# Encoder layer with differential attention, pooling branch, gates and feed-forward network

A Trainium2 kernel in Tile, and a series of changes to it. Each change is traced through the code, then its result is given.

The kernel normalises 1024 rows of `x`, runs eight attention heads as a software pipeline over 64 items, and then forms the branch, output and feed-forward products. The large products are cut into quarters and computed as seven products of sums, with each fp32 operand split into a high and a low part and multiplied three times by `mm3`. While the attention loop runs, generators prepare operands in the background: `weight_digits` writes `w_dig`, `weight_sums` writes `w_sum`, `y_pair` writes `y_sets`, and `fillers` computes the gates and the pooling branch. These generators share the two `raw` slots and the single `fu` and `mx` slots, whose tiles are first written in code order. Data dependencies order the engines, and `issue_after` edges place background work behind chosen instructions of the pipeline.

## The inputs

The reference program's inputs, by name, type and shape:

~~~text
x: float32 [1, 1024, 1024]
g_mix: float32 [1, 1024]
w_in: float32 [1, 1024, 3584]
w_pool_grp: float32 [1, 4, 128, 128]
pool_scale: float32 [1, 512]
g_q: float32 [1, 64]
g_k: float32 [1, 64]
lambda_qk: float32 [1, 4, 64]
g_sub: float32 [1, 128]
w_branch_pool: float32 [1, 512, 1024]
w_branch_attn: float32 [1, 1024, 1024]
w_gate: float32 [1, 1024, 2048]
b_gate: float32 [1, 2048]
w_out: float32 [1, 1024, 1024]
g_ffn: float32 [1, 1024]
w_up: float32 [1, 1024, 4096]
w_down: float32 [1, 4096, 1024]
~~~

## The kernel

This version passes the check below. Parts that the changes do not touch are left out, as marked.

~~~python
from contextlib import ExitStack, contextmanager, nullcontext
import concourse.bass as bass
import concourse.tile as tile
from concourse import mybir
from concourse.masks import make_identity
from concourse._compat import with_exitstack
F32 = mybir.dt.float32
F32R = mybir.dt.float32r
I32 = mybir.dt.int32
AF = mybir.ActivationFunctionType
ALU = mybir.AluOpType
AX = mybir.AxisListType
PSUM = bass.MemoryType.PSUM
DRAM = bass.MemoryType.DRAM
P = 128
S = 1024
D = 1024
NT = S // P
NK = D // P
H = 8
HD = 64
POOLD = 512
WINDOWS = (2, 4, 8, 16)
EPS = 1e-6
MASKED = 1.0e30
BIG = 3.0e38
LAMBDA_INIT = 0.2
N_U, N_W, N_RAW, N_V = 11, 8, 2, 6
N_FW, N_FR, N_FO = 4, 2, 2
N_Q, N_QN = 2, 3
N_Z, N_S, N_T, N_F = 2, 2, 2, 1
N_YU = 5
N_QKVW = 8 * H
NX = [-9, -9, -9, -9, 2, 2, 3, 3]
LX = [-2, -2, -2, -2, 0, 0, 1, 1]
FU = 170
N_W1, N_W2 = 9, 16
POOL_W = (3,)
G_DIST, G_COLS = 3, 2
O = "B1 C2 H7 D4 R8 E5 F6 W-2 A0"
ORDER = [(w[0], int(w[1:])) for w in O.split()]
G_FIRST, G_Z = 9, 13
F_FROM, F_PACE, F_UNITS = 4, 0.5, 34
SUM_AT = [39, 47, 49, 51, 53, 55, 59, 61]
DIG_AT = {6: 'fu', 8: 'mx', 10: 'fu', 12: 'mx', 14: 'fu', 16: 'mx', 18: 'fu', 20: 'mx'}
DIG_AT.update({g: 'r' for g in (11, 15, 19, 23, 31, 33, 35, 37)})
Y_AT = {16 * e + 25 + (2 + e // 2) * c: (e, c) for e in range(3) for c in range(2)}
A_RAW = {
    "1": lambda d: (d, 0), "2": lambda d: (d + 4, 0), "6": lambda d: (d, 0), "5": lambda d: (d, 1),
    "3": lambda d: (d + 4, 0), "7": lambda d: (d, 1), "4": lambda d: (d + 4, 1),
}
O_TAIL = "a0 70 n0 71 n1 72 n2 40 s0 n3 73 41 s1 42 t0 s2 43 t1 s3"
A_ROOM = {"1": 1, "2": 0, "6": 1, "5": 0, "3": 1, "7": 0, "4": 1}
N_OP, N_E1, N_E2, N_R1, N_R2 = 8, 11, 6, 4, 3
@with_exitstack
def encoder_kernel(
    ctx: ExitStack,
    tc: tile.TileContext,
    x: bass.AP,
    g_mix: bass.AP,
# ... lines 61 to 76 left out
):
# ... lines 78 to 82 left out
    const = ctx.enter_context(tc.tile_pool(name="const", bufs=1))
    dram = ctx.enter_context(tc.tile_pool(name="dram", bufs=1, space=DRAM))
    ops = ctx.enter_context(ExitStack())
    wpool = ops.enter_context(tc.tile_pool(name="wpool", bufs=1))
    mix = ctx.enter_context(ExitStack())
    hp0 = [mix.enter_context(tc.tile_pool(name=f"hp0{i}", bufs=4)) for i in "ab"]
    hp1 = mix.enter_context(tc.tile_pool(name="hp1", bufs=8))
    fwpool = mix.enter_context(tc.tile_pool(name="fwpool", bufs=N_FW))
    rpool = mix.enter_context(tc.tile_pool(name="rpool", bufs=N_RAW))
    fp = mix.enter_context(tc.tile_pool(name="fp", bufs=1))
    attn = mix.enter_context(ExitStack())
    fq = attn.enter_context(tc.tile_pool(name="fq", bufs=1))
    up = attn.enter_context(tc.tile_pool(name="up", bufs=N_U))
    ps_z = mix.enter_context(tc.tile_pool(name="ps_z", bufs=N_Z, space=PSUM))
    ps_f = mix.enter_context(tc.tile_pool(name="ps_f", bufs=N_F, space=PSUM))
    def pad(pool_, n):
        pool_.tile([P, n], F32, tag=f"pad{n}", name=f"pad{n}")
    pad(fq, 32)
    hcount = [0]
    def htile(shape, dt, name, th):
        if th == 0:
            hcount[0] += 1
        return (hp1 if th else hp0[(hcount[0] - 1) // 4 % 2]).tile(shape, dt, tag="H", name=name)
    def ut(shape, dt, name):
        return up.tile(shape, dt, tag="U", name=name)
    def raw(shape, name):
        return rpool.tile(shape, F32, tag="raw", name=name)
    def f(ap):
        return ap.bitcast(F32)
    def split(hi, lo, src, lo_eng=None):
        made = nc.scalar.copy(hi, src)
        (lo_eng or nc.vector).tensor_tensor(lo, src, f(hi), op=ALU.subtract)
        return made
    def mm3(ps, lhs_hi, lhs_lo, rhs_hi, rhs_lo, first, last, more=False):
        kw = {"skip_group_check": True} if more else {}
        nc.tensor.matmul(ps, lhs_hi, rhs_hi, start=first, stop=False, **kw)
        nc.tensor.matmul(ps, lhs_hi, rhs_lo, start=False, stop=False, **kw)
        return nc.tensor.matmul(ps, lhs_lo, rhs_hi, start=False, stop=last, **kw)
    wcount = [0]
    def wt(shape, name, dt=F32R):
        wcount[0] += 1
        if wcount[0] > N_QKVW and (wcount[0] - N_QKVW - 1) % (N_W + N_FW) >= N_W:
            return fw_tile(shape, name, dt)
        return w_tile(shape, name, (wcount[0] - 1 - (N_QKVW if wcount[0] > N_QKVW else 0)) % (N_W if wcount[0] <= N_QKVW else N_W + N_FW) // 4 % 2, dt)
    def w_tile(shape, name, i, dt=F32R):
        return wpool.tile(shape, dt, tag=f"W{int(i)}", name=name, bufs=N_W // 2)
    def fw_tile(shape, name, dt=F32R):
        return fwpool.tile(shape, dt, tag="fw", name=name)
    def fo_tile(name):
        return fp.tile([P, 528], F32, tag="fo", name=name, bufs=N_FO)
    def fr_tile(shape, name):
        return fp.tile(shape, F32, tag="fr", name=name, bufs=N_FR)
    def fu_tile(name):
        return fq.tile([P, S], F32, tag="fu", name=name)
    loads = {}
    def load_rows(src, r0, c0, name, tile_fn):
        rw = raw([P, 2, 512], f"r{name}")
        loads[name[:2]] = nc.sync.dma_start(rw, src[r0 : r0 + 2 * P, c0 : c0 + 512].rearrange("(kk p) c -> p kk c", p=P))
        ws = []
        for j in range(2):
            w = tile_fn([P, 2, 512], f"w{name}_{j}")
            split(w[:, 0], w[:, 1], rw[:, j, :], nc.gpsimd)
            ws.append(w)
        return ws
    def load_split(src, r0, name, tile_fn):
        rw = raw([P, S], f"r{name}")
        nc.sync.dma_start(rw, src[r0 : r0 + P, :])
        ts = []
# ... lines 151 to 155 left out
    def gate(gts, c):
        for gt, c0, c1 in gts:
            nc.sync.dma_start(gt, g_dram[c * P : (c + 1) * P, c0:c1])
            nc.scalar.activation(gt, gt, AF.Sigmoid, bias=zero)
    def whole(g):
        return [(g, 0, S)], [g[:, 0:512], g[:, 512:S]]
    def pair(t):
        return t[:, 0, :], t[:, 1, :]
    pad(const, 32)
    identf = const.tile([P, P], F32, name="identf")
    make_identity(nc, identf)
    ones = const.tile([P, P], F32R, name="ones")
    nc.gpsimd.memset(f(ones), 1.0)
    mhalf = const.tile([P, NT], F32, name="mhalf")
    nc.gpsimd.memset(mhalf, -0.5)
    inv = const.tile([P, 16], F32, name="inv")
    for i in range(16):
        nc.gpsimd.memset(inv[:, i : i + 1], 1.0 / (i + 1))
    cols = const.tile([P, 32], F32, name="cols")
    gs = const.tile([P, 1], F32, name="gs")
    zero = const.tile([P, 1], F32, name="zero")
    g_cols = const.tile([P, NK], F32, name="g_cols")
    y_dram = dram.tile([D, S], F32, name="y_dram")
    r_dram = dram.tile([H, S], F32, name="r_dram")
    p_dram = dram.tile([POOLD, S], F32, name="p_dram")
    g_dram = dram.tile([2 * D, S], F32, name="g_dram")
    yd = dram.tile([S, D], F32, name="yd")
    w_sum = {"o": [dram.tile([S // 2, D], F32, name=f"o_sum{i}") for i in range(2)]}
    w_dig = dram.tile([P, 4, 4, 2, 512], F32, name="w_dig")
    y_sets = [dram.tile([P, 4, 512], F32, name=f"ys{i}") for i in range(7)]
    def rsq(dst, ss, n, c):
        nc.vector.tensor_scalar(dst, ss, c, EPS, op0=ALU.mult, op1=ALU.add)
        nc.gpsimd.tensor_tensor(dst, dst, mhalf[:, :n], op=ALU.pow)
    def norm_transpose(xt, gb, t, dst, hn, small, banks):
        th, c0 = t // 4, (t % 4) * P
        ss = small.tile([P, 1], F32, tag="ss", name=f"ss{t}", bufs=2)
        rs = small.tile([P, 1], F32, tag="rs", name=f"rs{t}", bufs=2)
        nc.scalar.activation(hn, xt, AF.Square, accum_out=ss)
        rsq(rs, ss, 1, 1.0 / D)
        for j in range(2):
# ... lines 196 to 198 left out
            ps = trp.tile([P, 512], F32, tag=trtag, name=f"hps{t}_{j}")
# ... lines 200 to 208 left out
    def first_gates(c):
        with tc.issue_after(h_hi[c + 2].ins), tc.issue_after(loads["x3"].ins):
            yield
    def alloc_T(tile_fn, prefix, th):
        return {
            (kp, th, hl): tile_fn([P, 2, 512], F32R, f"{prefix}{kp}_{th}_{hl}", th)
            for kp in range(NK // 2)
            for hl in range(2)
        }
    def fill_w(src, c0, name):
        ws = []
        for j in range(2):
            rw = fr_tile([P, 4, P], f"fr{name}_{j}")
            loads["fw"] = nc.sync.dma_start(
                rw, src[j * 512 : (j + 1) * 512, c0 : c0 + P].rearrange("(kk p) c -> p kk c", p=P)
            )
            w = fw_tile([P, 2, 4, P], f"fw{name}_{j}")
            split(w[:, 0], w[:, 1], rw, nc.gpsimd)
            ws.append(w)
        return ws
    nb = [0]
    def spare_bank(name):
        nb[0] += 1
        pool, tag = (ps_f, "f") if nb[0] % 3 == 0 else (ps_z, "z")
        return pool.tile([P, 512], F32, tag=tag, name=name)
    def fill_bank(name):
        return ps_f.tile([P, 512], F32, tag="f", name=name)
# ... lines 236 to 244 left out
    def pool_group(g):
# ... lines 246 to 249 left out
        wg = fq.tile([P, 2, P], F32R, tag="wg", name=f"wgrp{g}")
        split(wg[:, 0, :], wg[:, 1, :], rg, nc.gpsimd)
        u = fu_tile(f"u{g}")
        for th in range(2):
# ... lines 254 to 274 left out
            m = fq.tile([P, 2, 512], F32R, tag="mx", name=f"mix{g}_{th}")
            split(m[:, 0, :], m[:, 1, :], cur[:, n0:n])
            yield
            ps = ps_f.tile([P, 512], F32, tag="f", name=f"yp{g}_{th}")
# ... lines 279 to 282 left out
    def gate_cols(c):
        with first_gates(c) if c < 3 else nullcontext():
            ws = fill_w(w_gate, c * P, f"gate{c}")
        for th in range(2):
# ... lines 287 to 291 left out
    def gates():
        for c in range(2 * NK - 2):
            yield from gate_cols(c)
        for gen in [gate_cols(c) for c in (2 * NK - 2, 2 * NK - 1)] * 2:
            next(gen)
            yield
    def fillers():
        gate_units = gates()
        for _ in range(G_FIRST):
            next(gate_units)
            yield
        for g in range(4):
            for _ in pool_group(g):
                yield
                next(gate_units)
                yield
        for _ in gate_units:
            yield
    def add(eng, out_, a, b):
        eng.tensor_tensor(out_, a, b, op=ALU.add)
    def sub(eng, out_, a, b):
        eng.tensor_tensor(out_, a, b, op=ALU.subtract)
    dve, pool = nc.vector, nc.gpsimd
    def y_pair(e, c):
        cs = slice(c * 256, (c + 1) * 256)
        def room(name, tag):
            if e == 2:
                return fq.tile([P, S], F32, tag=tag, name=name).rearrange("p (b c) -> p b c", b=4)
            return (raw if e < 2 else utf)([P, 4, 256], name)
        r, rb4 = room(f"yr{e}_{c}", "fu"), room(f"yb{e}_{c}", "mx")
        rbs = [rb4[:, 2 * i : 2 * i + 2, :] for i in range(2)]
        for i, rb in enumerate(rbs):
            d = 2 * e + i
            nc.sync.dma_start(
                r[:, 2 * i : 2 * i + 2, :],
                y_dram[d * P : (d + 1) * P, :].rearrange("p (j w) -> p j w", j=2)[:, :, cs],
            )
            nc.sync.dma_start(
                rb, r_dram[d : d + 1, :].rearrange("o (j w) -> o j w", j=2)[:, :, cs].to_broadcast([P, 2, 256])
            )
        yield
        for i, rb in enumerate(rbs):
            b = r[:, 2 * i : 2 * i + 2, :]
            dve.scalar_tensor_tensor(b, b, gs, rb, op0=ALU.mult, op1=ALU.mult)
        yield
        b11, b12, b21, b22 = (r[:, i, :] for i in range(4))
        t3, t2, t4 = rbs[0][:, 0, :], rbs[0][:, 1, :], rbs[1][:, 0, :]
        sub(dve, t3, b22, b12)
        sub(dve, b12, b12, b11)
        sub(dve, t2, b22, b12)
        sub(dve, t4, b21, t2)
        for i, t in enumerate((b11, b12, b21, b22, t3, t2, t4)):
            nc.sync.dma_start(y_sets[i][:, e, cs], t)
        yield
    def utf(shape, name):
        return ut(shape, F32, name)
    with ExitStack() as ph:
        sp = ph.enter_context(tc.tile_pool(name="sp", bufs=1))
        ps_s = ph.enter_context(tc.tile_pool(name="ps_s", bufs=N_S, space=PSUM))
        ps_o = ph.enter_context(tc.tile_pool(name="ps_o", bufs=1, space=PSUM))
        ps_t = ph.enter_context(tc.tile_pool(name="ps_t", bufs=N_T, space=PSUM))
        def s1(shape, dt, name, tag, bufs=1):
            return sp.tile(shape, dt, tag=tag, name=name, bufs=bufs)
        xs = {}
# ... lines 356 to 358 left out
        def behind():
            with ExitStack() as stack:
                for ins in queued.values():
                    stack.enter_context(tc.issue_after(ins))
                yield
        def q(make, *args, **kw):
            if not in_turn[0]:
                return make(*args, **kw)
            with behind():
                done = make(*args, **kw)
            queued[done.ins.engine] = done.ins
            return done
        def utf(shape, name):
            return ut(shape, F32, name)
        def kv_tiles(h):
            K = [ut([P, S], F32R, f"K{h}_{i}") for i in range(2)]
            V = [ut([P, 4, 2, P], F32R, f"V{h}_{i}") for i in range(2)]
            KV[h] = (K, V)
        def load_x(t):
            xs[t] = htile([P, D], F32, f"x{t}", 1) if t < 2 else ut([P, D], F32, f"x{t}")
            for c in range(0, D, 512 if t < 2 else D):
                e = c + 512 if t < 2 else D
                loads[f"x{t}"] = q(nc.sync.dma_start, xs[t][:, c:e], x[t * P : (t + 1) * P, c:e])
        w_qkv = w_in[:, POOLD:].rearrange("(kk p) (s c) -> p kk s c", p=P, s=3)
        Wh = {}
        raws = {}
        def load_w(h, kp, raw_fn=raw):
            rw = raw_fn([P, 2, 384], f"rqkv{h}_{kp}")
            for i in range(2):
                q(
                    nc.sync.dma_start, rw[:, i, :].rearrange("p (s c) -> p s c", s=3),
                    w_qkv[:, 2 * kp + i, :, h * P : (h + 1) * P],
                )
            raws[h, kp] = rw
        def hn_tile(t):
            if t == 0:
                return htile([P, D], F32, "hn0", 1)
            return fu_tile(f"hn{t}") if FU >> t & 1 else ut([P, D], F32, f"hn{t}")
        def norm_x(t):
            if t % 4 == 0:
                hT.update(alloc_T(htile, "hT", t // 4))
            norm_transpose(xs.pop(t), gmb, t, hT, hn_tile(t), sp, [(ps_t, "tr"), (ps_s, "sc")])
        def split_w(h, kp, eng):
            rw = raws.pop((h, kp))
            for i in range(2):
                w = wt([P, 2, 384], f"wqkv{h}_{2 * kp + i}")
                split(w[:, 0, :], w[:, 1, :], rw[:, i, :], eng)
                Wh.setdefault(h, []).append(w)
        KV = {}
        hT = {}
        warm = ps_o.tile([P, 512], F32, tag="o", name="warm")
        def warm_up(n):
            for i in range(n):
                q(
                    nc.tensor.matmul, warm[:, 0:256].rearrange("p (a b) -> p a b", a=2), ones,
                    ones.rearrange("p (a b) -> p a b", a=1).to_broadcast([P, 2, P]), start=True, stop=True,
                )
        act, dve, pol = nc.scalar, nc.vector, nc.gpsimd
        def early(shape, name):
            return htile(shape, F32, name, 1)
# ... lines 419 to 426 left out
        gqk = sp.tile([P, 2, HD], F32, name="gqk")
# ... lines 428 to 431 left out
        gg2 = sp.tile([P, 2, HD], F32, name="gg2")
        gcol = sp.tile([P, 1], F32, name="gcol")
        hT.update(alloc_T(htile, "hT", 0))
        gmb = ut([P, D], F32, "gmb")
        halves = [slice(0, 512), slice(512, D)]
        row = {}
        def squares(t):
            hn = hn_tile(t)
            ss, s1_, rs = (sp.tile([P, 1], F32, name=f"{n}{t}") for n in ("ssa", "ssb", "rsa"))
            xt = xs[t]
            row[t] = xt, hn, ss, s1_, rs
            n = 512 if t < 2 else D
            q(act.activation, hn[:, 0:n], xt[:, 0:n], AF.Square, accum_out=ss)
# ... lines 445 to 459 left out
        def scale_1():
            xt, hn, ss, s1_, rs = row[1]
            q(dve.tensor_scalar, rs, s1_, ss, 1.0 / D, op0=ALU.add, op1=ALU.mult)
            q(pol.tensor_tensor, rs, rs, mhalf[:, 0:1], op=ALU.pow)
        def turn(t, j):
# ... lines 465 to 471 left out
            ps = pool_.tile([P, 512], F32, tag=tag, name=f"hps{t}_{j}")
# ... lines 473 to 477 left out
        def split_h(t, kp, ps):
            src = ps[:, kp % 2 * 256 : (kp % 2 + 1) * 256].rearrange("p (a b) -> p a b", a=2)
            hi, lo = (hT[kp, 0, hl][:, :, t * P : (t + 1) * P] for hl in range(2))
            h_hi[t] = q(act.copy, hi, src)
            q(dve.tensor_tensor, lo, src, f(hi), op=ALU.subtract)
# ... lines 483 to 491 left out
        g_ps = ps_f.tile([P, 512], F32, tag="f", name="g_ps")
# ... lines 493 to 496 left out
        for j in range(2):
            gb = ps_z.tile([P, 512], F32, tag="z", name=f"gb{j}")
# ... lines 499 to 533 left out
        for kp in range(4):
            split_h(2, kp, h2[kp // 2])
        with behind():
            norm_x(3)
        in_turn[0] = True
        rows = sp.tile([32, P], F32, name="rows")
# ... lines 540 to 546 left out
        dist = sp.tile([P, S], F32, name="dist")
        def distances():
            di = ut([P, S], I32, "di")
            nc.gpsimd.iota(di, pattern=[[-1, S]], base=S - P, channel_multiplier=1)
            nc.scalar.activation(dist, di, AF.Abs)
            nc.gpsimd.memset(dist[0:64, S - 64 : S], MASKED)
        def columns():
            cols_ps = ps_t.tile([P, 512], F32, tag="tr", name="cols_ps")
            nc.tensor.transpose(cols_ps[:, 0:32], rows, identf[0:32, 0:32])
            nc.vector.tensor_copy(cols, cols_ps[:, 0:32])
            nc.tensor.transpose(cols_ps[:, P : 2 * P], gg2.rearrange("p a b -> p (a b)"), identf)
            nc.vector.tensor_copy(gcol, cols_ps[:, P : P + 1])
            nc.vector.tensor_scalar(gs, cols[:, 20:21], 1.0 - LAMBDA_INIT, None, op0=ALU.mult)
        def small_params():
            nc.vector.tensor_tensor(lp, lqk[:, 0:4:2, :], lqk[:, 1:4:2, :], op=ALU.mult)
            nc.vector.tensor_reduce(ls, lp, axis=AX.X, op=ALU.add)
            nc.scalar.activation(ls, ls, AF.Exp)
            nc.vector.scalar_tensor_tensor(
                nlam, ls[:, 1:2], -LAMBDA_INIT, ls[:, 0:1], op0=ALU.add, op1=ALU.subtract
            )
        lp = sp.tile([P, 2, HD], F32, name="lp")
        ls = sp.tile([P, 2], F32, name="ls")
        nlam = sp.tile([P, 1], F32, name="nlam")
# ... lines 570 to 572 left out
        SS = {}
        sq = sp.tile([P, 4, HD + 1], F32, name="sq")
        nc.gpsimd.memset(sq[:, :, HD : HD + 1], EPS)
        gghs, scored, powered, exped = {}, [None], [None], [None]
        def head_start(h):
            kv_tiles(h)
            Zs[h] = sp.tile([P, 2, NT], F32, tag="Z", name=f"Z{h}", bufs=2)
            SS[h] = sp.tile([P, NT], F32, tag="SS", name=f"SS{h}", bufs=2)
            gghs[h] = sp.tile([P, 1], F32, tag="ggh", name=f"ggh{h}", bufs=2)
            if h == 0:
                pad(sp, 32)
        def stage_qkv(h, t):
            th, c0 = t // 4, (t % 4) * P
            z = ps_z.tile([P, 512], F32, tag="z", name=f"z{h}_{t}")
# ... lines 587 to 593 left out
        def stage_prep(h, t):
            th = t // 4
            V = KV[h][1]
            z = st[h, t]["z"]
            ms = sp.tile([P, 4], F32, tag="ms", name=f"ms{h}_{t}", bufs=3)
# ... lines 599 to 613 left out
        def stage_qkT(h, t):
# ... lines 615 to 617 left out
            K = KV[h][0]
            tr = ps_t.tile([P, 512], F32, tag="tr", name=f"tk{h}_{t}")
# ... lines 620 to 626 left out
            Q = sp.tile([P, 2, 2, 2 * P], F32R, tag="Q", name=f"Q{h}_{t}", bufs=N_Q)
# ... lines 628 to 643 left out
        def stage_scores(h, t):
            K, Q = KV[h][0], st[h, t]["Q"]
# ... lines 646 to 651 left out
            nm = sp.tile([P, 2, 2], F32, tag="nm", name=f"nm{h}_{t}", bufs=3)
            Z = Zs[h]
            o0 = S - P - P * t
            for i in range(2):
                last = None
                step = 384 if t == 4 else 512
                for b, c in enumerate(range(0, n, step)):
                    w = min(step, n - c)
                    sc = ps_s.tile([P, 512], F32, tag="sc", name=f"sc{h}_{t}_{i}_{c}")
# ... lines 661 to 681 left out
            cf = sp.tile([P, 1], F32, tag="cf", name=f"cf{h}_{t}", bufs=3)
# ... lines 683 to 706 left out
        def stage_aT(h, t):
# ... lines 708 to 712 left out
            for j in range((t + 4) // 4):
                nb = min(4, t + 1 - 4 * j)
                ta = ps_t.tile([P, 512], F32, tag="tr", name=f"ta{h}_{t}_{j}")
# ... lines 716 to 725 left out
        def stage_pv(h, p):
            V, views = KV[h][1], ATs.pop((h, p))[0]
            po = ps_o.tile([P, 512], F32, tag="o", name=f"po{h}_{p}")
            nkt = 2 * p + 2
# ... lines 730 to 748 left out
        def stage_ssq(h, p):
            po, oq, oqs = st.pop((h, p, "o"))
            nc.tensor.matmul(po[:, 256:512], ones, oqs[:, 0, :], start=True, stop=False)
            nc.tensor.matmul(po[:, 256:512], ones, oqs[:, 1, :], start=False, stop=True)
# ... lines 753 to 759 left out
        def stage_norm(h):
            rz = sp.tile([P, NT], F32, tag="rz", name=f"rz{h}")
            r = sp.tile([P, NT], F32, tag="r", name=f"r{h}")
# ... lines 763 to 768 left out
            tr = ps_t.tile([P, 512], F32, tag="tr", name=f"trr{h}")
            nc.tensor.transpose(tr[0:NT, 0:P], r, identf)
            rT = sp.tile([NT, P], F32, tag="rT", name=f"rT{h}")
            nc.scalar.copy(rT, tr[0:NT, 0:P])
            nc.scalar.dma_start(r_dram[h].rearrange("(t q) -> t q", q=P), rT)
            yield
        with behind():
            small_params()
        in_turn[0] = False
        N = H * NT
# ... lines 779 to 803 left out
        def weight_sums(n, d, c):
            eng = nc.gpsimd
            r = raw([P, 4, 256], f"ws{n}{d}_{c}")
            def rows_of(t, d):
                return t[d * P : (d + 1) * P, :].rearrange("p (j c) -> p j c", j=2)[:, :, c * 256 : (c + 1) * 256]
            for i in range(2):
                nc.sync.dma_start(r[:, 2 * i : 2 * i + 2, :], rows_of(w_out, d + 4 * i))
            b11, b12, b21, b22 = (r[:, i, :] for i in range(4))
            yield
            sub(eng, b11, b12, b11)
            sub(eng, b12, b22, b12)
            sub(eng, b22, b22, b11)
            sub(eng, b21, b21, b22)
            for i in range(2):
                nc.sync.dma_start(rows_of(w_sum[n][i], d), r[:, 2 * i : 2 * i + 2, :])
            yield
        def item_tile(name, room):
            if room == "r":
                return raw([P, 8, P], name)
            return fq.tile([P, S], F32, tag=room, name=name).rearrange("p (b c) -> p b c", b=8)
        def weight_digits(e, c, room):
            cs, eng = slice(c * P, (c + 1) * P), nc.gpsimd
            t = item_tile(f"wd{e}_{c}", room)
            for i in range(2):
                d = 2 * e + i
                nc.sync.dma_start(
                    t[:, 2 * i : 2 * i + 2, :],
                    w_branch_attn[d * P : (d + 1) * P, :].rearrange("p (j c) -> p j c", j=2)[:, :, cs],
                )
            yield
            b11, b12, b21, b22 = (t[:, i, :] for i in range(4))
            with tc.issue_after(powered[0].ins):
                add(eng, b22, b12, b22)
                sub(eng, b12, b11, b12)
                sub(eng, b11, b22, b11)
                sub(eng, b21, b21, b11)
            yield
            lo, hi = t[:, 0:4, :], t[:, 4:8, :]
            with tc.issue_after(exped[0].ins):
                nc.scalar.copy(hi.bitcast(F32R), lo)
            yield
            with tc.issue_after(powered[0].ins):
                sub(eng, lo.bitcast(F32R), lo, hi)
            for h, src in enumerate((hi, lo)):
                nc.sync.dma_start(w_dig[:, e, :, h, cs], src)
            yield
        dig_gens = {}
        sums = [("o", d, c) for d in range(4) for c in range(2)]
        digs = [(e, c) for e in range(4) for c in range(4)]
        units, made = fillers(), 0
        for g in range(-2, N + 10):
            for t in range(4, NT):
                if LX[t] == g:
                    load_x(t)
            for t in range(1, NT):
                if NX[t] == g:
                    with tc.issue_after(h_hi[t - 2].ins) if t < 6 else nullcontext():
                        norm_x(t)
            if g == G_DIST:
                with behind():
                    distances()
            if g == G_COLS:
                columns()
            for a, gen in dig_gens.items():
                if 0 < g - a < 4:
                    next(gen)
            if g in DIG_AT:
                dig_gens[g] = weight_digits(*digs.pop(0), DIG_AT[g])
                with tc.issue_after(loads["x7"].ins), tc.issue_after(loads["fw"].ins):
                    next(dig_gens[g])
            if g in SUM_AT:
                sum_gen = weight_sums(*sums.pop(0))
                next(sum_gen)
            if g - 1 in SUM_AT:
                with tc.issue_after(powered[0].ins):
                    next(sum_gen)
            if g in Y_AT:
                y_gens[g] = y_pair(*Y_AT[g])
                next(y_gens[g])
            for n in (1, 2):
                if g - n in Y_AT:
                    with tc.issue_after(scored[0].ins):
                        next(y_gens[g - n])
            gens = {}
            for tok in ORDER:
                if tok not in gens:
                    i = g - tok[1]
                    gens[tok] = stage(tok[0], i) if 0 <= i < N else iter(())
                next(gens[tok], None)
            for gen in gens.values():
                for _ in gen:
                    pass
            while made < F_UNITS and made < (g - F_FROM) * F_PACE:
                next(units)
                made += 1
        for _ in units:
            pass
    vpool = attn.enter_context(tc.tile_pool(name="vpool", bufs=N_V))
    pb = mix.enter_context(tc.tile_pool(name="pb", bufs=5, space=PSUM))
    nbank = [0]
    def vt(shape, dt, name):
        return vpool.tile(shape, dt, tag="V", name=name)
    def bank(name):
        nbank[0] += 1
        i = nbank[0] % 8
        if 1 <= i <= 3:
            return (ps_f if i == 3 else ps_z).tile([P, 512], F32, tag="f" if i == 3 else "z", name=name)
        return pb.tile([P, 512], F32, tag="b", name=name)
    def ypt_tile(shape, dt, name, th):
        return htile(shape, dt, name, 0)
    def tmp(name):
        nbank[1] += 1
        return fr_tile([P, 512], name) if nbank[1] % 4 in (1, 2) else fo_tile(name)[:, 0:512]
    nbank.append(0)
    def o_bank(name, i):
        p, tag = ((ps_z, "z"), (ps_z, "z"), (ps_f, "f"), (pb, "b"))[i]
        return p.tile([P, 512], F32, tag=tag, name=name)
    mp, ws_bp = [], {}
    def gate_tile(name, n):
        tag = "mx" if n % 2 else "fu"
        return fq.tile([P, S], F32, tag=tag, name=name)
    def load_bp(d):
        rw = raw([P, 4, 2 * P], f"rbp{d}")
        nc.sync.dma_start(
            rw, w_branch_pool[0 : 4 * P, d * P : (d + 2) * P].rearrange("(kk p) c -> p kk c", p=P)
# ... lines 929 to 933 left out
    def half(d, th):
        return mp[d][:, th * 512 : (th + 1) * 512]
    def gated_pool(d):
        gp = gate_tile(f"gp{d}", d)
        gate(whole(gp)[0], d)
        mp.append(htile([P, S], F32, f"mp{d}", 1))
        w = ws_bp.pop(d)
        for th in range(2):
            ps = bank(f"bp{d}_{th}")
# ... lines 943 to 945 left out
    BY = {"1": 0, "5": 1, "2": 2, "3": 3, "7": 4, "6": 5, "4": 6}
    WA = {"1": (0, 0), "2": (1, 0), "4": (1, 1)}
    W_DIG = {"6": 0, "7": 1, "3": 2, "5": 3}
    B_ORDER = "1265734"
    wa, by_ = {}, {}
    def wa_set(j):
        n = B_ORDER.index(j)
        room = fw_tile if n % 3 == 0 else lambda shape, name: w_tile(shape, name, n % 3 == 1)
        wa[j] = []
        for e in (0, 2):
            if j in WA:
                i, dh = WA[j]
                rw = raw([P, 2, 512], f"ra{j}_{e}")
                rows_ = w_branch_attn[:, dh * 512 : (dh + 1) * 512].rearrange("(e i p) c -> p e i c", i=2, p=P)
                nc.sync.dma_start(rw, rows_[:, e : e + 2, i, :])
            for k in range(2):
                w = room([P, 2, 512], f"wa{j}_{e + k}")
                if j in WA:
                    split(w[:, 0], w[:, 1], rw[:, k, :], nc.gpsimd)
# ... lines 965 to 976 left out
    def b_product(ps, j, i):
        c = slice(i * P, (i + 1) * P)
        for d in range(4):
            mm3(
                ps, wa[j][d][:, 0, c], wa[j][d][:, 1, c], *pair(by_[j][d]),
                j in "125" and d == 0, d == 3, j not in "125",
            )
    def kept4(name):
        ts = [hp0[0].tile([P, S], F32, tag="H", name=f"{name}{i}") for i in range(2)]
        return [ts[i // 2][:, i % 2 * 512 : (i % 2 + 1) * 512] for i in range(4)]
    def merge(d, th, k, eng):
        ga = tmp(f"ga{d}_{th}")
        gate([(ga, th * 512, (th + 1) * 512)], NK + d)
        out_ = ga if k.space == PSUM else k
        nc.vector.tensor_tensor(out_, k, ga, op=ALU.mult)
        add(eng, half(d, th), half(d, th), out_)
    def a_set(j, d):
        t = hp0[A_ROOM[j]].tile([P, 2, 512], F32R, tag="H", name=f"A{j}_{d}")
        a_sets.setdefault(j, []).append(t)
        lo = t[:, 1, :], half(*A_RAW[j](d)), f(t[:, 0, :])
        nc.scalar.copy(t[:, 0, :], lo[1])
        a_last[0] = nc.vector.tensor_tensor(*lo, op=ALU.subtract)
# ... lines 999 to 1014 left out
    X = [pb.tile([P, 512], F32, tag="b", name=f"bX{i}") for i in range(4)]
# ... lines 1016 to 1021 left out
    Y = [o_bank(f"bY{i}", i) for i in range(4)]
# ... lines 1023 to 1035 left out
    Z = [o_bank(f"bZ{i}", i) for i in range(4)]
# ... lines 1037 to 1061 left out
    def pool_of(stack, name, bufs, space=None, side=None):
        kw = {} if space is None else {"space": space}
        return stack.enter_context(
            tc.tile_pool(name=name, bufs=bufs, reuse_waits="tile", side=side, **kw)
        )
# ... lines 1067 to 1074 left out
    Bq = {
        q: tuple(nb_pool.tile([P, 4, 512], F32R, tag="h", name=f"B{q}{i}") for i in "hl")
        for q in ("11", "21")
    }
    gfb = nt.tile([P, D], F32, name="gfb")
    nc.sync.dma_start(gfb, g_ffn[0].partition_broadcast(P))
    y = {}
    W_SRC = {
# ... lines 1083 to 1085 left out
    def w_set(j):
        src, d0, dh = W_SRC[j]
        room = fw_tile if j in "67" else lambda shape, name: w_tile(shape, name, j not in "23")
        ws = []
        for d in (0, 2):
            ws += load_rows(src, (d0 + d) * P, dh * 512, f"o{j}_{d}", room)
        return ws
    def o_product(ps, j, t, ws):
        c0 = t * P
        for d in range(4):
            a = a_sets[j][d]
            mm3(
                ps, a[:, 0, c0 : c0 + P], a[:, 1, c0 : c0 + P], ws[d][:, 0, :], ws[d][:, 1, :],
                j not in "6534" and d == 0, d == 3, j in "6534",
            )
    def x_rows(dst, t, dh):
        nc.sync.dma_start(dst, x[t * P : (t + 1) * P, dh * 512 : (dh + 1) * 512])
    def y_done(src, t, dh):
        nc.sync.dma_start(yd[t * P : (t + 1) * P, dh * 512 : (dh + 1) * 512], src)
    def b_split(q, c0, src, eng):
        hi, lo = Bq[q]
        return split(hi[:, :, c0 : c0 + P], lo[:, :, c0 : c0 + P], src, eng)
    scaled, squares = {}, {}
    def square(t, j, src, sq):
        if t not in squares:
            squares[t] = const.tile([P, 2], F32, tag="nss", name=f"nss{t}", bufs=4)
        nc.scalar.activation(sq, src, AF.Square, accum_out=squares[t][:, j : j + 1])
    def norm_scale(t, src):
        ss = squares.pop(t)
        rs = const.tile([P, 1], F32, tag="nrs", name=f"nrs{t}", bufs=2)
        yn = y[t]
# ... lines 1117 to 1124 left out
    def norm_turn(t, bank_fn):
        yn = y[t]
        ps = [bank_fn(j, f"hb{t}_{j}") for j in range(2)]
        for j, b in enumerate(ps):
            for i in range(4):
                k = 4 * j + i
                nc.tensor.transpose(b[:, i * P : (i + 1) * P], yn[:, k * P : (k + 1) * P], identf)
        return [b.rearrange("p (a b) -> p a b", a=4) for b in ps]
    nd = dram.tile([4, P, 4, P], F32, name="nd")
    def first_half(t):
        b11, b21 = norm_turn(t, lambda j, name: o_bank(name, 2 * (t % 2) + j))
        b_split("11", t * P, b11, dve)
        b_split("21", t * P, b21, dve)
        r11, d21 = (tmp(f"{n}_{t}").rearrange("p (a b) -> p a b", a=4) for n in ("r11", "d21"))
        nc.scalar.copy(r11, b11)
        sub(dve, d21, b21, r11)
        nc.sync.dma_start(nd[t], d21)
    kept_b, turned = {}, {}
    def second_scale(t):
        y[t] = py[t % 4].tile([P, D], F32, tag="y", name=f"y{t}")
        square(t, 0, half(t - 4, 0), y[t][:, 0:512])
        norm_scale(t, [half(t - 4, 0), half(t, 0)])
    def second_turn(t, b):
        kept_b[t] = y[t].rearrange("p (q a b) -> p q a b", q=2, a=4)
        for j in range(2):
            for i in range(4):
                k = 4 * j + i
                turned[t] = nc.scalar.activation(
                    kept_b[t][:, j, i, :], b[j][:, i, :], AF.Copy, scale=cols[:, 21 + k : 22 + k]
                )
    ws = {j: w_set(j) for j in "12"}
    X = [o_bank(f"oX{t}", t) for t in range(4)]
    for t in range(4):
        y[t] = py[t].tile([P, D], F32, tag="y", name=f"y{t}")
# ... lines 1159 to 1164 left out
    for t in range(4):
        ps = pb.tile([P, 512], F32, tag="b", name=f"oY{t}")
# ... lines 1167 to 1173 left out
    def keep_sum(t, dh):
        k = half(t + 4 * dh, 0)
        xr = tmp(f"xr{t}_{dh}")
        x_rows(xr, 4 + t, dh)
        add(dve, k, X[t], xr)
# ... lines 1179 to 1197 left out
    Y = {}
    for step in O_TAIL.split():
        t = int(step[1])
        if step[0] == "7":
            Y[t] = pb.tile([P, 512], F32, tag="b", name=f"oZ{t}")
# ... lines 1203 to 1230 left out
    def ev(name, shape=(P, 512)):
        return e1.tile(list(shape), F32, tag="ev", name=name)
    for q in ("T2", "T1", "T3", "22", "T4"):
        Bq[q] = tuple(hpT[q].tile([P, 4, 512], F32R, tag="h", name=f"B{q}{i}") for i in "hl")
    T1s, T2_made = {}, {}
    def second_half(t, after=None):
        c0 = (t - 4) * P
        if after is not None:
            with tc.issue_after(after.ins):
                second_turn(t, norm_turn(t, lambda j, name: bm.tile([P, 512], F32, tag="ZW"[j], name=name)))
        t1, t2 = (ev(f"{n}_{t}", (P, 4, P)) for n in ("t1", "t2"))
        T1s[t] = t1
        cs = slice(c0, c0 + P)
        sub(dve, t1, kept_b[t][:, 0], f(Bq["11"][0][:, :, cs]))
        sub(dve, t1, t1, f(Bq["11"][1][:, :, cs]))
        sub(dve, t2, kept_b[t][:, 1], t1)
        T2_made[t] = b_split("T2", c0, t2, dve)
    T4s = {}
    def combine(q):
# ... lines 1250 to 1253 left out
        for t in range(4, NT):
# ... lines 1255 to 1263 left out
            else:
                t4 = T4s[t]
                sub(dve, t4, t4, t3)
                b_split(q, c0, t4, dve)
    NP = w_up.shape[1] // 256
    U_NAMES = ("11", "12", "22", "S1", "S2", "S3", "S4")
    ud = {
        (n, q): dram.tile([P, 2, 512], F32, name=f"ud{n}_{q}") for n in U_NAMES for q in range(NP // 2)
    }
    SIDES = {
# ... lines 1274 to 1276 left out
    ADDS = "673"
    made = {}
    def u_product(ps, j, a):
        hi, lo = Bq[SIDES[j][1]]
        for k in range(4):
            made[j] = mm3(
                ps, a[:, 0, k, :], a[:, 1, k, :], hi[:, k, :], lo[:, k, :],
                j not in ADDS and k == 0, k == 3, j in ADDS,
            )
    def a_op(p, name, src, eng):
        a = w_tile([P, 2, 4, P], f"A{name}_{p}", name not in ("11", "12"))
        with ExitStack() as later:
            if p == 0 and name in ("S3", "22") or p == 4:
                later.enter_context(tc.issue_after(turned[NT - 1].ins))
            split(a[:, 0], a[:, 1], src, eng)
        return a
    def up_pair(p):
        cols_p = w_up[:, p * 2 * P : (p + 1) * 2 * P].rearrange("(kk p) (i c) -> i p kk c", p=P, i=2)
        def load(i, pool_):
            r = pool_.tile([P, NK, P], F32, tag="rw", name=f"wu{p}_{i}")
            with ExitStack() as later:
                if p < 4:
                    later.enter_context(tc.issue_after(loads["o4" if p else "o7"].ins))
                nc.sync.dma_start(r, cols_p[i])
            return {f"{i + 1}{j + 1}": r[:, 4 * j : 4 * j + 4, :] for j in range(2)}
        A = load(0, pr1)
        X = bx.tile([P, 512], F32, tag="X", name=f"X{p}", bufs=4)
        Y = (by if p % 2 else bx).tile([P, 512], F32, tag="Y", name=f"Y{p}")
# ... lines 1305 to 1308 left out
        C = {}
        def finish(q, ps, r):
            add(dve, r, ps, r)
            nc.scalar.activation(r, r, AF.Relu)
            nc.scalar.activation(r, r, AF.Square)
            C[q] = r
        def store(name, src, queue=nc.sync):
            queue.dma_start(ud[name, p // 2][:, p % 2, :], src)
        finish("11", Y, x1)
        store("11", C["11"], nc.scalar)
        yield
        A.update(load(1, pr2[p > 0 and p % 3 != 1]))
        yield
        S1, S2, S3, S4 = (
            (e2[1] if p % 3 and p != 1 else e2[0] if i > 2 else es).tile(
# ... lines 1324 to 1333 left out
        Z = zp.tile([P, 512], F32, tag=zt, name=f"Z{p}", bufs=zb)
# ... lines 1335 to 1343 left out
        W = bm.tile([P, 512], F32, tag="W", name=f"W{p}")
# ... lines 1345 to 1367 left out
    for p in range(2):
        for _ in range(2 - p):
            next(pairs[p])
        now, tc.cur_priority = tc.cur_priority, prio
        second_half(6 + p, made["1"])
        prio, tc.cur_priority = tc.cur_priority, now
    AHEAD = 4
    for p, q in enumerate(("T1", "T3", "22", "T4")):
        if p > 1:
            next(pairs[p])
        if q == "T3":
            body = tc.cur_priority
        with ExitStack() as later:
            if p:
                later.enter_context(tc.issue_after(T2_made[NT - 1].ins))
            combine(q)
    norms.close()
# ... lines 1385 to 1391 left out
    for p in range(NP):
        if p == NP - 1:
            last_pair = tc.cur_priority
        if p + 1 < NP:
            if p + 1 >= AHEAD:
                next(pairs[p + 1])
            next(pairs[p + 1])
        for _ in pairs[p]:
            pass
# ... lines 1401 to 1413 left out
    NQ = NP // 2
    T1s, T2s = {}, {}
    def kept(tag, q):
        return pd.tile([P, 2, 512], F32, tag=tag, name=f"{tag}_{q}", bufs=NQ)
    def keep(name):
        return pd.tile([P, 512], F32, tag="kp", name=name, bufs=12)
    def quarter(j, q, ab, dh):
        nraw[1] += j not in "1t"
        first = q % 4 < 2 if j == "1" else j != "t" and nraw[1] % 3 == 0
        r = prws[0 if first else 1].tile([P, 2, 512], F32, tag="rw", name=f"wd{j}_{q}_{ab}{dh}")
        nc.sync.dma_start(r, wd[ab, :, q, :, dh * 512 : (dh + 1) * 512])
        return r
    def second(j, q):
# ... lines 1427 to 1440 left out
        if j == "7":
            b22, b12 = quarter(j, q, 1, 1), quarter(j, q, 0, 1)
            sub(dve, b22, b22, b12)
            return b22
        b21 = quarter(j, q, 1, 0)
        sub(dve, b21, b21, T2s[q])
        return b21
    b11 = {}
    def t1_made(q):
        b12 = quarter("t", q, 0, 1)
        T1s[q] = kept("T1", q)
        sub(dve, T1s[q], b12, b11.pop(q))
    def operands(j, q):
        nraw[0] += 1
        ur = purs[nraw[0] > 2 and nraw[0] % 2].tile([P, 2, 512], F32, tag="ur", name=f"ur{j}_{q}")
        nc.sync.dma_start(ur, ud[SIDES[j][0], q])
        out_ = []
        for n, src, pool_ in (("u", ur, puo), ("w", second(j, q), puo if (j, q) == ("1", 0) else pwo)):
            hi, lo = (pool_.tile([P, 2, 512], F32R, tag="op", name=f"{n}{j}_{q}{x}") for x in "hl")
# ... lines 1460 to 1484 left out
    def residual(name, t, dh):
        r = pd.tile([P, 512], F32, tag="yr", name=f"{name}{t}{dh}", bufs=3)
        nc.sync.dma_start(r, yd[t * P : (t + 1) * P, dh * 512 : (dh + 1) * 512])
        return r
    def with_residual(banks, name, th, dh):
        got = []
        for t in range(4):
            k = keep(f"{name}{t}")
            add(dve, k, banks[t], residual(name, 4 * th + t, dh))
            got.append(k)
        return got
# ... lines 1496 to 1504 left out
    def four(tag):
        return [bd.tile([P, 512], F32, tag=tag, name=f"D{tag}{t}", bufs=4) for t in range(4)]
# ... lines 1507 to 1509 left out
    DX = four("a")
    d_product(DX, "1", early=early)
    x1 = with_residual(DX, "x1y", 0, 0)
    DY = four("b")
# ... lines 1514 to 1517 left out
    DZ = four("b")
# ... lines 1519 to 1525 left out
    DV = four("a")
    d_product(DV, "4", True)
    finish_out(DV, U3, 1, 0, True)
_INS = [
# ... lines 1530 to 1532 left out
_OUTS = [((1, 1024, 1024), "float32")]
def kernel(**inputs):
# ... lines 1535 to 1541 left out
    for name in _INS:
        a = _np.ascontiguousarray(inputs[name])
        arrays[f"in_{name}_dram"] = a
        args.append(nc.dram_tensor(f"in_{name}_dram", a.shape, _mybir.dt.from_np(a.dtype), kind="ExternalInput").ap())
    for i, (shape, dtype) in enumerate(_OUTS):
        dt = _mybir.dt.from_np(_np.dtype(dtype))
        args.append(nc.dram_tensor(f"out_{i}_dram", shape, dt, kind="ExternalOutput").ap())
    with _tile.TileContext(nc, schedule_with_timeline_sim=True) as tc:
        encoder_kernel(tc, *args)
    r = _run(nc, [arrays], core_ids=[0])
# ... lines 1552 to 1554 left out
~~~

## The check

Each version is built for the chip and then run in the instruction-level simulator with its race detector on. The run must end, and the outputs must be finite and agree with the reference within bounds. A version can fail by a data race (a PSUM bank conflict among them), a semaphore race, a deadlock, NaN or inf, wrong values, a read of memory that it has not written, or a refusal by the build. The simulator fills memory that was never written with NaN and refuses most reads of bytes that still belong to an earlier tile. Tile gives a tile its slot at its first write; tiles of one tag take their slots in the order in which the code first writes them, while other ready work may be reordered; a deadlock over slots is found when the kernel is built.

## Change 1, to the kernel above

~~~diff
--- before.py
+++ after.py
@@ -339,7 +339,7 @@
         sub(dve, t3, b22, b12)
         sub(dve, b12, b12, b11)
         sub(dve, t2, b22, b12)
-        sub(dve, t4, b21, t2)
+        sub(dve, t4, t2, b21)
         for i, t in enumerate((b11, b12, b21, b22, t3, t2, t4)):
             nc.sync.dma_start(y_sets[i][:, e, cs], t)
         yield
~~~

In `y_pair`, the change swaps the operands of the last subtraction, so `t4` now holds `t2 - b21` where it held `b21 - t2`. Two things are to be checked: whether the sign of `t4`, stored in `y_sets[6]`, matches the sign with which the product "4" enters the output, and whether the write of `t4` leaves `b21` and `t2` intact for their stores.

`BY` gives product "4" index 6, and `WA` gives it `(1, 1)`: the quarter of `w_branch_attn` with the odd 128-row blocks of the contraction and the second output half, here A22. In `b_product` the start argument `j in "125" and d == 0` is false for "4". The Trainium skill's PSUM page says that a matmul without `first_mm` adds where the bits are set. The product is added to sums already in its bank, and `merge` only multiplies by the gate and adds.

For the second output half and first 512 tokens, A21·b11 + A22·b21 is needed. Products "1", "6" and "7", with the sums formed in `weight_digits`, give A21·b11 + A22·t2. Adding A22·(b21 − t2) completes it; adding A22·(t2 − b21) leaves A21·b11 + A22·(2·t2 − b21). The sign is wrong.

`t4` is plane 2 of `rb4`, `t2` is plane 1, and `b21` is plane 2 of `r`. The subtraction writes neither source, so their stores stay right. Those tokens get a wrong attention branch.

Verdict: it gives wrong values.

Result: the version gave wrong values.

~~~text
output 0 (1, 1024, 1024): relative error 8.019e-01 (under 2e-2 is asked for); farthest at (0, 228, 909): 10.895548820495605 for -2.3987960815429688
~~~

## Change 2, to the kernel above

This one passes the check and is taken as given; a later change starts from it.

~~~diff
--- before.py
+++ after.py
@@ -41,10 +41,10 @@
 ORDER = [(w[0], int(w[1:])) for w in O.split()]
 G_FIRST, G_Z = 9, 13
 F_FROM, F_PACE, F_UNITS = 4, 0.5, 34
-SUM_AT = [39, 47, 49, 51, 53, 55, 59, 61]
+SUM_AT = [35, 37, 47, 49, 51, 53, 55, 65]
 DIG_AT = {6: 'fu', 8: 'mx', 10: 'fu', 12: 'mx', 14: 'fu', 16: 'mx', 18: 'fu', 20: 'mx'}
-DIG_AT.update({g: 'r' for g in (11, 15, 19, 23, 31, 33, 35, 37)})
-Y_AT = {16 * e + 25 + (2 + e // 2) * c: (e, c) for e in range(3) for c in range(2)}
+DIG_AT.update({g: 'r' for g in (9, 11, 13, 17, 19, 21, 29, 31)})
+Y_AT = {16 * e + 25 + 2 * c: (e, c) for e in range(3) for c in range(2)}
 A_RAW = {
     "1": lambda d: (d, 0), "2": lambda d: (d + 4, 0), "6": lambda d: (d, 0), "5": lambda d: (d, 1),
     "3": lambda d: (d + 4, 0), "7": lambda d: (d, 1), "4": lambda d: (d + 4, 1),
@@ -219,7 +219,7 @@
         ws = []
         for j in range(2):
             rw = fr_tile([P, 4, P], f"fr{name}_{j}")
-            loads["fw"] = nc.sync.dma_start(
+            nc.sync.dma_start(
                 rw, src[j * 512 : (j + 1) * 512, c0 : c0 + P].rearrange("(kk p) c -> p kk c", p=P)
             )
             w = fw_tile([P, 2, 4, P], f"fw{name}_{j}")
@@ -869,8 +869,7 @@
                     next(gen)
             if g in DIG_AT:
                 dig_gens[g] = weight_digits(*digs.pop(0), DIG_AT[g])
-                with tc.issue_after(loads["x7"].ins), tc.issue_after(loads["fw"].ins):
-                    next(dig_gens[g])
+                next(dig_gens[g])
             if g in SUM_AT:
                 sum_gen = weight_sums(*sums.pop(0))
                 next(sum_gen)
~~~

## Change 3, on top of change 2

~~~diff
--- before.py
+++ after.py
@@ -314,11 +314,8 @@
     dve, pool = nc.vector, nc.gpsimd
     def y_pair(e, c):
         cs = slice(c * 256, (c + 1) * 256)
-        def room(name, tag):
-            if e == 2:
-                return fq.tile([P, S], F32, tag=tag, name=name).rearrange("p (b c) -> p b c", b=4)
-            return (raw if e < 2 else utf)([P, 4, 256], name)
-        r, rb4 = room(f"yr{e}_{c}", "fu"), room(f"yb{e}_{c}", "mx")
+        r = (raw if e < 3 else utf)([P, 4, 256], f"yr{e}_{c}")
+        rb4 = (raw if e < 3 else utf)([P, 4, 256], f"yb{e}_{c}")
         rbs = [rb4[:, 2 * i : 2 * i + 2, :] for i in range(2)]
         for i, rb in enumerate(rbs):
             d = 2 * e + i
~~~

The change makes `y_pair` take both its tiles from `raw` for `e` equal to 2, in place of the `fu` and `mx` tiles of `fq`. Two things are to be checked: whether `y_pair(2, 0)` can release both `raw` slots without waiting on `y_pair(2, 1)`, and whether the remaining users of `fu` and `mx` still obtain their slots in an order without a cycle.

`raw` has `N_RAW` = 2 slots. The sum of 55 takes its second step at 56, and at 57 `yr2_0` and `yb2_0` take both slots. In iteration 59 the loads into `yr2_1` and `yb2_1` are traced first and wait for a release. The third step of `y_pair(2, 0)` has four subtractions and seven stores. They touch only that pair's tiles and columns 0:256 of `y_sets`, and the `issue_after` edge around the step names a `scored[0]` from iteration 58 or earlier. Nothing in the step needs `y_pair(2, 1)`. The stores are ready work and pass the waiting loads, so both slots come free. The pair of 59 ends at 61, before the sum of 65.

`fu` and `mx` have one slot each, and each loses two tiles. The remaining tiles keep their relative order. A tile that waited for `yr2_1` or `yb2_1` now waits for the last remaining tile ahead of it, which those two had already followed. Every wait left on these two tags was implied in the version it starts from, so no cycle can appear through them.

Verdict: it passes the check.

Result: the version passed the check.

## Change 4, to the kernel above

~~~diff
--- before.py
+++ after.py
@@ -314,11 +314,8 @@
     dve, pool = nc.vector, nc.gpsimd
     def y_pair(e, c):
         cs = slice(c * 256, (c + 1) * 256)
-        def room(name, tag):
-            if e == 2:
-                return fq.tile([P, S], F32, tag=tag, name=name).rearrange("p (b c) -> p b c", b=4)
-            return (raw if e < 2 else utf)([P, 4, 256], name)
-        r, rb4 = room(f"yr{e}_{c}", "fu"), room(f"yb{e}_{c}", "mx")
+        r = (raw if e < 3 else utf)([P, 4, 256], f"yr{e}_{c}")
+        rb4 = (raw if e < 3 else utf)([P, 4, 256], f"yb{e}_{c}")
         rbs = [rb4[:, 2 * i : 2 * i + 2, :] for i in range(2)]
         for i, rb in enumerate(rbs):
             d = 2 * e + i
~~~

The change makes `y_pair` take both its tiles from `raw` for `e` equal to 2, in place of the `fu` and `mx` tiles of `fq`. Two things are to be checked: whether the `raw` slots come free in order for `y_pair` at 57 and 60 and `weight_sums` at 59 and 61, and whether the `issue_after` edges on `scored[0]` and `powered[0]` close no cycle with those slot waits.

The first writes on `raw`, which has two slots, now run: both tiles of `y_pair(2, 0)` at 57, a sum at 59, both tiles of `y_pair(2, 1)` at 60, a sum at 61. The sum of 55 ended at 56. The sum of 59 waits for the third step of `y_pair(2, 0)`, traced later in the same iteration, which reads only its own tiles. At 60 the second step of that sum is traced ahead of the new pair, so the pair finds one slot from `y_pair(2, 0)` and one from the sum. The sum of 61 waits for the pair's third step at 62, which reads nothing of the sum.

The generators advance ahead of the stages in each iteration, so `scored[0]` at 62 is an instruction of 61 or earlier, and `powered[0]` likewise. An edge places the background instruction behind the named one and never the reverse. The third step of `y_pair(2, 1)` thus waits at most for attention work of an earlier iteration, the sum of 61 for that step, and neither edge points back to the sum. The chain ends without a circle. `fu` and `mx` lose two tiles each, and the tiles left there keep their order and wait for less.

Verdict: it passes the check.

Result: the version passed the check.
